# A change to a kernel

A Trainium2 kernel in Tile. Each change is traced through the code before it is run; then its result is given, and at the end why.

## The inputs

From the reference program:

~~~python
D_MODEL = 1024
BATCH = 1
SEQ = 1024
DEPTH = 1
HEAD_DIM = 64
BLOCK_Q = 128
N_SB_HEADS = 4
DIL_PATTERNS = ((128, 1), (512, 4), (2048, 16))
N_DIL_GROUPS = len(DIL_PATTERNS)
N_DIL_HEADS = 4
N_FOX_HEADS = 4
N_DIFF_HEADS = 4
DIFF_QK_DIM = HEAD_DIM // 2
N_BRANCH = 4
BRANCH_WIDTH = 4 * HEAD_DIM
D_FF = 4 * D_MODEL
RMS_EPS = 1e-6
N_ALIBI = N_DIL_GROUPS * N_DIL_HEADS + N_DIFF_HEADS
SB_W = N_SB_HEADS * HEAD_DIM
DIL_W = N_DIL_GROUPS * N_DIL_HEADS * HEAD_DIM
FOX_W = N_FOX_HEADS * HEAD_DIM
DIFF_QK_W = N_DIFF_HEADS * 2 * DIFF_QK_DIM
DIFF_V_W = N_DIFF_HEADS * HEAD_DIM
GATE_W = N_BRANCH * D_MODEL
SPLIT_SIZES = (SB_W,) * 3 + (DIL_W,) * 3 + (FOX_W,) * 3 + (N_FOX_HEADS,) + (DIFF_QK_W, DIFF_QK_W, DIFF_V_W) + (GATE_W,)
D_IN = sum(SPLIT_SIZES)
SPLIT_OFFSETS = tuple(sum(SPLIT_SIZES[:i + 1]) for i in range(len(SPLIT_SIZES) - 1))
kernel_name = 'hybrid_gated_four_mixer_decoder'
_drawn_inputs = setup_inputs
def setup_inputs(seed: int = 0) -> dict:
    key = jax.random.key(seed)
    ks = jax.random.split(key, 16)
    nrm = lambda k, shape, scale: jax.random.normal(k, shape, jnp.float32) * scale
    return {
        'x': nrm(ks[0], (BATCH, SEQ, D_MODEL), 1.0),
        'mix_norm_g': 1.0 + nrm(ks[1], (DEPTH, D_MODEL), 0.05),
        'w_in': nrm(ks[2], (DEPTH, D_MODEL, D_IN), D_MODEL ** -0.5),
        'b_forget': jax.random.uniform(ks[3], (DEPTH, N_FOX_HEADS), jnp.float32, 1.0, 4.0),
        'lambda_q1': nrm(ks[4], (DEPTH, DIFF_QK_DIM), 0.1),
        'lambda_k1': nrm(ks[5], (DEPTH, DIFF_QK_DIM), 0.1),
        'lambda_q2': nrm(ks[6], (DEPTH, DIFF_QK_DIM), 0.1),
        'lambda_k2': nrm(ks[7], (DEPTH, DIFF_QK_DIM), 0.1),
        'diff_norm_g': 1.0 + nrm(ks[8], (DEPTH, HEAD_DIM), 0.05),
        'w_branch': nrm(ks[9], (DEPTH, N_BRANCH, BRANCH_WIDTH, D_MODEL), BRANCH_WIDTH ** -0.5),
        'w_out': nrm(ks[10], (DEPTH, D_MODEL, D_MODEL), D_MODEL ** -0.5),
        'mlp_norm_g': 1.0 + nrm(ks[11], (DEPTH, D_MODEL), 0.05),
        'w_up': nrm(ks[12], (DEPTH, D_MODEL, D_FF), D_MODEL ** -0.5),
        'w_down': nrm(ks[13], (DEPTH, D_FF, D_MODEL), D_FF ** -0.5),
        'final_norm_g': 1.0 + nrm(ks[14], (D_MODEL,), 0.05),
    }
def setup_inputs(seed=0):
    import zlib
    import numpy as np
    out = dict(_drawn_inputs(seed))
    spreads = {}
    factors = {'lambda_k1': 3.351, 'lambda_q2': 6.506, 'lambda_k2': 6.227, 'diff_norm_g': 2.957}
    for name, (base, spread) in spreads.items():
        noise = np.random.default_rng([zlib.crc32(name.encode()), seed]).standard_normal(out[name].shape)
        drawn = base * np.exp(spread * noise) if base else spread * noise
        out[name] = __import__('jax').numpy.asarray(drawn.astype(out[name].dtype))
    for name, factor in factors.items():
        out[name] = (out[name] * factor).astype(out[name].dtype)
    return out
~~~

## The kernel

This version passes the check below. Parts that the changes do not touch are left out, as marked.

~~~python
import math
from contextlib import ExitStack
import numpy as np
import concourse.bass as bass
import concourse.tile as tile
from concourse import mybir
from concourse.masks import make_identity
from concourse._compat import with_exitstack
F32 = mybir.dt.float32
F32R = mybir.dt.float32r
BF16 = mybir.dt.bfloat16
I32 = mybir.dt.int32
# ... lines 13 to 15 left out
PSUM = bass.MemoryType.PSUM
DRAM = bass.MemoryType.DRAM
P = 128
T = 1024
D = 1024
NT = T // P
# ... lines 22 to 28 left out
DIF_Q, DIF_K, DIF_V = 3844, 4100, 4356
GATE = 4612
SLOPES = [float(np.float32(2.0 ** (-8.0 * j / 16))) for j in range(1, 17)]
DIL_SLOPES = (SLOPES[0:4], SLOPES[8:12], SLOPES[12:16])
# ... lines 33 to 42 stand in the diff
    ctx: ExitStack,
    tc: tile.TileContext,
    x: bass.AP,
    mix_norm_g: bass.AP,
# ... lines 47 to 61 left out
):
# ... lines 63 to 66 left out
    dram = ctx.enter_context(tc.tile_pool(name="dram", bufs=1, space=DRAM))
    const = ctx.enter_context(tc.tile_pool(name="const", bufs=1))
    wp = ctx.enter_context(tc.tile_pool(name="wp", bufs=1))
    small = ctx.enter_context(tc.tile_pool(name="small", bufs=1))
    ident = const.tile([P, P], F32, name="ident")
    make_identity(nc, ident)
    ident_b = const.tile([P, P], BF16, name="ident_b")
# ... lines 74 to 78 left out
    zero_col = const.tile([P, 1], F32, name="zero_col")
# ... lines 80 to 83 left out
    def nm(s):
        uid[0] += 1
        return f"{s}_{uid[0]}"
    def wpiece(src, shape):
        n = int(np.prod(shape))
        raw = wp.tile([P, 520], F32, tag="wr", bufs=NWR, name=nm("wr"))[:, :n]
        hi = wp.tile([P, 520], F32R, tag="wh", bufs=NWH, name=nm("wh"))[:, :n]
        lo = wp.tile([P, 520], F32R, tag="wl", bufs=NWH, name=nm("wl"))[:, :n]
        if len(shape) == 2:
            pat = "p (a b) -> p a b"
            nc.sync.dma_start(raw.rearrange(pat, a=shape[0]), src)
        else:
            pat = None
# ... lines 97 to 102 left out
    def wcols(w, off, n):
        kk = 512 // n if n <= 256 else 2
        kk = max(1, kk)
        res = []
# ... lines 107 to 113 left out
        for i, ((ah, al), (bh, bl)) in enumerate(pairs):
# ... lines 115 to 117 left out
    def evac_hi(o, i, scale=1.0):
        nc.scalar.activation(o, i, AF.Copy, scale=scale)
    def evac_lo(o, i, hi, scale=1.0):
# ... lines 121 to 130 left out
    def rms_rstd(xt, sq, n):
        ss = small.tile([P, 1], F32, tag="ss", bufs=4, name=nm("ss"))
        nc.scalar.activation(sq, xt, AF.Square, accum_out=ss)
        return rstd_of(ss, n)
    ys_d = [[dram.tile([P, T], F32, name=f"ys_{n}_{p}") for p in range(2)] for n in range(4)]
    dil_d = [[dram.tile([P, T], F32, name=f"dil_{g}_{p}") for p in range(2)] for g in range(3)]
# ... lines 137 to 139 left out
    cum_d = dram.tile([4, T], F32, name="cum")
    qk_d, v_d = {}, {}
    H = 512
    NH = NK // 2
    PRODUCTS = (("a11", "b11"), ("s2", "t2"), ("a12", "b21"), ("s1", "t1"), ("s3", "t3"), ("s4", "b22"),
# ... lines 145 to 149 left out
        o = [wp.tile([P, 520], F32R, tag=s, bufs=NWH, name=nm(s))[:, :H] for s in ("wh", "wl")]
# ... lines 151 to 153 left out
    hTp = hT_pool_c.enter_context(tc.tile_pool(name="hT", bufs=1, side="right", reuse_waits="tile"))
# ... lines 155 to 158 left out
    cq = small.tile([P, 4, NT], F32, name="cq")
# ... lines 160 to 164 left out
    with ExitStack() as pctx:
# ... lines 166 to 170 left out
        pr_ = pctx.enter_context(tc.tile_pool(name="pr", bufs=1, reuse_waits="tile"))
        def st_tile(n, dt=F32R):
            return pr_.tile([P, 2, H], dt, tag="st", bufs=5, name=nm(n))
        def v_out(key, b0, per, i, c0=0):
# ... lines 175 to 193 left out
        for key in ("fox", "dif", "dil0", "dil1", "dil2", "sb"):
            v_d[key] = [dram.tile([T, 4 * 64], F32, name=nm("v_d")) for _ in range(2)]
        with tc.tile_pool(name="p0", bufs=1, reuse_waits="tile") as p0:
# ... lines 197 to 243 left out
        pp = pctx.enter_context(tc.tile_pool(name="pp", bufs=1, reuse_waits="tile"))
        turn = [0]
# ... lines 246 to 255 left out
                        q = wp.tile([P, 520], F32, tag="wr", bufs=NWR, name=nm("wr"))[:, :H]
# ... lines 257 to 261 left out
        def seven(q, wide, out):
# ... lines 263 to 290 left out
            s1, s2 = [], []
            for s in lanes:
                s1.append(pp.tile([P, H], F32, tag="s", bufs=4, name=nm("s1")))
                s2.append(pp.tile([P, H], F32, tag="s", bufs=4, name=nm("s2")))
# ... lines 295 to 322 left out
        def out_qk(key, scale, dil):
            qk_d[key] = [dram.tile([2, P, T], F32, name=nm("qk_d")) for _ in range(2)]
            def f(c, th, lane, i):
                st = st_tile("qs")
                n = H // dil
                if dil == 1:
                    hi, lo, i_ = st[:, 0], st[:, 1], i
                else:
                    hi, lo = (st[:, s].rearrange("p (r n) -> p r n", r=dil) for s in range(2))
                    i_ = i.rearrange("p (n r) -> p r n", r=dil)
                sc = 1.0 if c else scale
                evac_hi(hi, i_, sc)
                evac_lo(lo, i_, hi, sc)
                d = qk_d[key][c]
                if dil == 1:
                    nc.scalar.dma_start(d[:, :, th * H:(th + 1) * H].rearrange("s p t -> p s t"), st.bitcast(F32))
                else:
                    for s, o in enumerate((hi, lo)):
                        nc.scalar.dma_start(
                            d[s].rearrange("p (r n) -> p r n", r=dil)[:, :, th * n:(th + 1) * n], o.bitcast(F32))
            return f
        def out_v(keys):
            def f(c, th, lane, i):
                v_out(keys[c], 4 * th + 2 * lane, 2, i)
            return f
        def out_gate(nds):
            def f(c, th, lane, i):
                if c == 0 and th == 0:
                    r = st_tile("gs", F32)[:, 0]
                    nc.scalar.copy(r, i)
                    i = r
                nc.scalar.dma_start(gl_d[nds[c]][:, th * H:(th + 1) * H], i)
            return f
        jobs = []
        for pr in range(2):
# ... lines 358 to 364 left out
        for name, qo, ko, scale in (("fox", FOX_Q, FOX_K, -0.125), ("sb", SB_Q, SB_K, 0.125)):
            for pr in range(2):
                jobs.append(((qo + pr * P, ko + pr * P), 0, out_qk((name, pr), scale, 1)))
        for _ in range(NG_PROJ):
            nds = (ahead.pop(0), ahead.pop(0))
            jobs.append(([gate_off(*nd) for nd in nds], 0, out_gate(nds)))
        nxt = load(jobs[0][0], jobs[0][1])
        for i, (offs, wide, out_) in enumerate(jobs):
            q = nxt
# ... lines 374 to 381 stand in the diff
        mask_sb = const.tile([P, P], BF16, name="mask_sb")
        nc.gpsimd.memset(mask_sb, 0.0)
        nc.gpsimd.affine_select(mask_sb, mask_sb, pattern=[[-1, P]], base=-1, channel_multiplier=1,
                                compare_op=ALU.is_ge, fill=-BIG)
        mask_fox = const.tile([P, P], BF16, name="mask_fox")
        nc.gpsimd.memset(mask_fox, 0.0)
        nc.gpsimd.affine_select(mask_fox, mask_fox, pattern=[[-1, P]], base=0, channel_multiplier=1,
                                compare_op=ALU.is_ge, fill=BIG)
        ones_blk_f = wp.tile([P, P], F32, tag="wr", bufs=NWR, name="ones_blk_f")
# ... lines 391 to 402 left out
        lam_in = wp.tile([P, 520], F32, tag="wr", bufs=NWR, name="lam_in")[:, :128].rearrange("p (a b) -> p a b", a=4)
# ... lines 404 to 412 left out
        neg_lam = const.tile([P, 1], F32, name="neg_lam")
# ... lines 414 to 421 left out
        dist = ap_.tile([P, T], F32, tag="s", bufs=NS, name="dist")
        nc.vector.tensor_copy(dist, di)
        nc.gpsimd.affine_select(dist, dist, pattern=[[-1, T]], base=896, channel_multiplier=1,
                                compare_op=ALU.is_ge, fill=BIG)
        dist_w = ap_.tile([P, 256], F32, name="dist_w")
        nc.gpsimd.affine_select(dist_w, dist[:, 768:1024], pattern=[[1, 256]], base=0, channel_multiplier=-1,
                                compare_op=ALU.is_ge, fill=BIG)
        dist_c = ap_.tile([P, P], F32, name="dist_c")
        par = ap_.tile([P, P], I32, tag="ptile", bufs=NPT, name="par")
# ... lines 431 to 476 stand in the diff
        def stat(n, w=1):
            return small.tile([P, w], F32, tag="st", bufs=24, name=nm(n))
        def qk_mm(ps, q, k, kl, qs, ks, stop=True):
            nc.tensor.matmul(ps, q[:, qs], k[:, ks], start=True, stop=False, skip_group_check=True)
            nc.tensor.matmul(ps, q[:, qs], kl[:, ks], start=False, stop=stop, skip_group_check=True)
        def pv(o_ps, groups):
            banks, cur, n = [], [], 0
            for g in groups:
                if n + len(g[2]) > 4:
                    banks.append(cur)
                    cur, n = [], 0
                cur.append(g)
                n += len(g[2])
            banks.append(cur)
            for bank in banks:
                n = sum(len(g[2]) for g in bank) * P
                ps = ps_t.tile([P, 512], F32, tag="t", name=nm("pt"))
                c = 0
                for g in bank:
                    for blk in g[2]:
                        nc.tensor.transpose(ps[:, c:c + P], blk, ident)
                        c += P
                hi = ap_.tile([P, 512], F32R, tag="ptile", bufs=NPT, name=nm("pth"))
                lo = ap_.tile([P, 512], F32R, tag="ptile", bufs=NPT, name=nm("ptl"))
                nc.scalar.copy(hi[:, :n], ps[:, :n])
                nc.vector.tensor_sub(lo[:, :n], ps[:, :n], hi[:, :n].bitcast(F32))
                c = 0
                for v, c0, blks, st, sp in bank:
                    w = len(blks) * P
                    nc.tensor.matmul(o_ps[:, c0:c0 + w], v, hi[:, c:c + w], start=st, stop=False,
                                     skip_group_check=True)
                    nc.tensor.matmul(o_ps[:, c0:c0 + w], v, lo[:, c:c + w], start=False, stop=sp,
                                     skip_group_check=True)
                    c += w
        def o_evac(o_ps, y, h, th, dil):
            tmp = ap_.tile([64, 512], F32, tag="ptile", bufs=NPT, name=nm("otmp"))
            nc.scalar.copy(tmp, o_ps[64:128])
            yr = y[64 * h:64 * h + 64]
            if dil == 1:
                nc.vector.tensor_add(yr[:, th * 512:(th + 1) * 512], o_ps[0:64], tmp)
            else:
                c = dil // 2
                yo = yr.rearrange("p (n r) -> p r n", r=dil)[:, th * c:(th + 1) * c, :]
                nc.vector.tensor_add(yo, o_ps[0:64].rearrange("p (r n) -> p r n", r=c),
                                     tmp.rearrange("p (r n) -> p r n", r=c))
        def chunks(w):
            if w <= 512:
# ... lines 524 to 534 stand in the diff
                else:
                    gr.append((v, c0, bl, kb == 0, False))
            pv(o_ps, gr)
        def y_tile():
            return ap_.tile([P, T], F32, tag="y", bufs=1, name=nm("y"))
        def gate_ahead(n, dm):
            ws = wcols(w_in, gate_off(n, dm), P)
            for th in range(2):
                sl = slice(th * 512, th * 512 + 512)
                ps = ps_lin.tile([P, 512], F32, tag="lin", name=nm("lg"))
                mm3(ps, [(ws[k], (hTh[:, k, sl], hTl[:, k, sl])) for k in range(NK)])
                g = wp.tile([P, 520], F32, tag="wr", bufs=NWR, name=nm("gs"))[:, :512]
# ... lines 547 to 581 stand in the diff
            fx = ap_.tile([P, 512], F32, tag="ptile", bufs=NPT, name="fx")
            t1, t2, t3, t4 = (fx[:, j * n:(j + 1) * n] for j in range(4))
            nc.scalar.activation(t1, f, AF.Abs)
            nc.scalar.activation(t1, t1, AF.Exp, scale=-1.0)
# ... lines 586 to 597 left out
            nc.vector.tensor_tensor_scan(cm, one_col[:n].to_broadcast([n, P]), ls, 0.0, op0=ALU.mult, op1=ALU.add)
            nc.tensor.matmul(ps[:n, P:P + 1], cmask, cm[:, P - 1:P], start=True, stop=True, skip_group_check=True)
            off = small.tile([n, 1], F32, name="off")
            nc.vector.tensor_copy(off, ps[:n, P:P + 1])
            nc.vector.tensor_scalar_add(cm, cm, off)
# ... lines 603 to 679 stand in the diff
                sl = slice(th * 512, th * 512 + 512)
                sq = s_tile("sq")[:, 0:512]
                sh = ap_.tile([P, 512], F32R, tag="ptile", bufs=NPT, name=nm("sh"))
                slo = ap_.tile([P, 512], F32R, tag="ptile", bufs=NPT, name=nm("slo"))
# ... lines 684 to 691 left out
                nc.scalar.activation(m, ps, AF.Identity, bias=eps_col)
                nc.scalar.activation(r0, m, AF.Ln)
                nc.scalar.activation(r0, r0, AF.Exp, scale=-0.5)
                nc.vector.tensor_mul(m, m, r0)
                nc.vector.tensor_mul(m, m, r0)
                nc.vector.tensor_scalar(m, m, -0.5, 1.5, op0=ALU.mult, op1=ALU.add)
# ... lines 698 to 744 stand in the diff
            sb = small.tile([64, P], F32, tag="stt", bufs=2, name=nm("stt"))
            nc.scalar.copy(sb, ps[:64, :P])
            nc.scalar.dma_start(st_d[g].rearrange("a h (b p) -> (a h b) p", p=P), sb)
        def dil_weights():
            raw, tok = s_tile("dwr")[0:32], s_tile("dwt")[0:32]
            mns, ls = [], []
            for kind, lst in ((0, mns), (1, ls)):
                for g, dil in enumerate(DILATION):
                    c = slice((3 * kind + g) * P, (3 * kind + g + 1) * P)
                    if g == 0:
                        nc.sync.dma_start(raw[:, c], st_d[g][kind].rearrange("h (b p) -> (h b) p", p=P))
                        lst.append(raw[:, c])
                        continue
                    for h in range(4):
                        nc.sync.dma_start(raw[8 * h:8 * h + 8, c].rearrange("b (r n) -> b r n", r=dil),
                                          st_d[g][kind][h].rearrange("(r b n) -> b r n", r=dil, b=NT))
                    nc.vector.tensor_copy(tok[:, c].rearrange("p (n r) -> p r n", r=dil),
                                          raw[:, c].rearrange("p (r n) -> p r n", r=dil))
                    lst.append(tok[:, c])
            mall = tok[:, 0:P]
            nc.vector.tensor_tensor(mall, mns[0], mns[1], op=ALU.min)
            nc.vector.tensor_tensor(mall, mall, mns[2], op=ALU.min)
            for g in range(3):
                nc.vector.tensor_sub(mns[g], mns[g], mall)
                nc.scalar.activation(mns[g], mns[g], AF.Exp, scale=-1.0)
                nc.vector.tensor_mul(ls[g], ls[g], mns[g])
            nc.vector.tensor_add(ls[0], ls[0], ls[1])
            nc.vector.tensor_add(ls[0], ls[0], ls[2])
            nc.vector.reciprocal(ls[1], ls[0])
# ... lines 774 to 817 stand in the diff
    psA = ctx.enter_context(tc.tile_pool(name="psA", bufs=4, space=PSUM, reuse_waits="tile"))
    psB = ctx.enter_context(tc.tile_pool(name="psB", bufs=4, space=PSUM, reuse_waits="tile"))
    m_ctx = ctx.enter_context(ExitStack())
    hT_pool_c.close()
    mp = m_ctx.enter_context(tc.tile_pool(name="mp", bufs=1, reuse_waits="tile"))
    mh, ml = ([mp.tile([P, NK, 512], F32R, name=f"m{s}_{th}") for th in range(2)] for s in "hl")
    with tc.tile_pool(name="gate", bufs=1, reuse_waits="tile") as gp:
# ... lines 825 to 856 left out
        def gate(n, dm):
            res = []
            for th in range(2):
                sl = slice(th * 512, th * 512 + 512)
                sg = gp.tile([P, 512], F32, tag="sg", bufs=8, name=nm("sg"))
# ... lines 862 to 868 left out
        nxt = gate(*seq[0])
        for i, (n, dm) in enumerate(seq):
            if i % NK == 0:
                ys = split_y(n)
            if i % 2 == 0:
                dp = dm - dm % 2
                bh, bl = wpiece(w_branch[n, :, dp * P:(dp + 2) * P].rearrange("(k p) c -> p k c", p=P), (2, 256))
            sgs = nxt
            if i + 1 < len(seq):
                nxt = gate(*seq[i + 1])
            for th in range(2):
                sl = slice(th * 512, th * 512 + 512)
                sg = sgs[th]
# ... lines 882 to 889 left out
                add = (nc.vector, nc.gpsimd)[th].tensor_add
# ... lines 891 to 901 left out
    h2a = h2a_c.enter_context(tc.tile_pool(name="h2a", bufs=1, reuse_waits="tile", side="right"))
    rw_c = ctx.enter_context(ExitStack())
    rwp = rw_c.enter_context(tc.tile_pool(name="rwp", bufs=1, reuse_waits="tile", side="right"))
    x1_c = ctx.enter_context(ExitStack())
    x1p = x1_c.enter_context(tc.tile_pool(name="x1p", bufs=1, reuse_waits="tile", side="right"))
    tb = {i: [h2a.tile([P, NH, H], F32R, name=f"{i}{s}") for s in "hl"] for i in ("b11", "b21")}
# ... lines 908 to 917 left out
        ss = small.tile([P, 1], F32, tag="ss", bufs=4, name=nm("ss"))
# ... lines 919 to 946 left out
        res = {}
        for n, k0, c0 in (("a11", 0, 0), ("a12", NH, 0), ("a22", NH, P), ("a21", 0, P)):
            src = w_up[k0 * P:(k0 + NH) * P, j * 256 + c0:j * 256 + c0 + P].rearrange("(k p) c -> p k c", p=P)
            if j == 0:
                q = wp.tile([P, 520], F32, tag="wr", bufs=NWR, name=nm("wr"))[:, :H]
# ... lines 952 to 956 left out
    q0 = load_pair(0)
# ... lines 958 to 960 left out
    upt = up_c.enter_context(tc.tile_pool(name="upt", bufs=1, reuse_waits="tile"))
    tb["b22"] = [upt.tile([P, NH, H], F32R, name=f"b22{s}") for s in "hl"]
    for i, m in (("t2", mh[0]), ("t1", ml[0]), ("t3", mh[1]), ("t4", ml[1])):
        tb[i] = [m[:, 0:NH], m[:, NH:NK]]
# ... lines 965 to 988 left out
    up_ = up_c.enter_context(tc.tile_pool(name="up", bufs=1, reuse_waits="tile"))
# ... lines 990 to 1048 left out
    pre = ctx.enter_context(tc.tile_pool(name="pre", bufs=1, reuse_waits="tile", side="right"))
    dn = ctx.enter_context(tc.tile_pool(name="dn", bufs=1, reuse_waits="tile"))
# ... lines 1051 to 1056 left out
            o = wp.tile([P, 520], F32, tag="wr", bufs=NWR, name=nm("br"))[:, :H]
# ... lines 1058 to 1082 left out
        a_, b_ = PRODUCTS[n]
# ... lines 1084 to 1089 left out
    def down(n, key, last, apart=0):
# ... lines 1091 to 1115 left out
        ss = small.tile([P, 1], F32, tag="ss", bufs=4, name=nm("ss"))
# ... lines 1117 to 1134 left out
    for t, ps in down(0, "x", False):
# ... lines 1136 to 1138 left out
    for t, ps in down(5, "z", True):
        add(t, 1, ps)
    for t, ps in down(2, "x", True):
# ... lines 1142 to 1145 left out
    for t, ps in down(4, "w", False):
        add(t + NH, 1, ps)
        early(t, 0)
    for t, ps in down(1, "y", False):
        nc.vector.tensor_add(us[t], ps, us[t])
        nc.gpsimd.tensor_add(x2[t + NH][:, lo_], x2[t + NH][:, lo_], us[t])
    for t, ps in down(3, "y", True):
# ... lines 1153 to 1156 left out
    for t, ps in down(6, "w", True, APART):
# ... lines 1158 to 1162 left out
def kernel(**inputs):
# ... lines 1164 to 1170 left out
    for name in _INS:
        a = _np.ascontiguousarray(inputs[name])
        arrays[f"in_{name}_dram"] = a
        args.append(nc.dram_tensor(f"in_{name}_dram", a.shape, _mybir.dt.from_np(a.dtype), kind="ExternalInput").ap())
# ... lines 1175 to 1182 left out
~~~

## The check

Each version is built for the chip and then run in the instruction-level simulator with its race detector on. The run must end, and the outputs must be finite and agree with the reference within bounds. A version can fail by a data race, a semaphore race, a deadlock, NaN or inf, wrong values, a read of memory that it has not written, or a refusal by the build. The simulator fills memory that was never written with NaN and refuses most reads of bytes that still belong to an earlier tile. Tile gives a tile its slot at its first write; tiles of one tag take their slots in the order in which the code first writes them, while other ready work may be reordered; a deadlock over slots is found when the kernel is built.

## Change 1, to the kernel above

~~~diff
--- before.py
+++ after.py
@@ -33,10 +33,10 @@
 DIF_SLOPES = SLOPES[4:8]
 DILATION = (1, 4, 8)
 NG_PROJ = 5
-N_GATE = (2, 3, 2, 3, 1, 0, 1, 0, 1, 1, 1, 1, 3, 3)
+N_GATE = (2, 2, 2, 2, 1, 0, 1, 0, 1, 0, 1, 0, 1, 0, 1, 0, 1, 1, 1, 1, 2, 1, 1, 0)
 EVAC_LEAD = 1000
 ORDER_N = (3, 2, 1, 0)
-NWR, NWH, NS, NPT, NQK = 4, 4, 5, 6, 8
+NWR, NWH, NS, NPT, NK_, NQ_ = 4, 4, 10, 8, 4, 4
 LAM_INIT = 0.8 - 0.6 * math.exp(0.0)
 @with_exitstack
 def kernel_body(
@@ -374,8 +374,8 @@
             nxt = load(jobs[i + 1][0], jobs[i + 1][1]) if i + 1 < len(jobs) else None
             seven(q, wide, out_)
     with ExitStack() as actx:
-        ps_lin = actx.enter_context(tc.tile_pool(name="ps_lin", bufs=3, space=PSUM))
-        ps_sc = actx.enter_context(tc.tile_pool(name="ps_sc", bufs=2, space=PSUM))
+        ps_lin = actx.enter_context(tc.tile_pool(name="ps_lin", bufs=2, space=PSUM))
+        ps_sc = actx.enter_context(tc.tile_pool(name="ps_sc", bufs=3, space=PSUM))
         ps_t = actx.enter_context(tc.tile_pool(name="ps_t", bufs=2, space=PSUM))
         ps_o = actx.enter_context(tc.tile_pool(name="ps_o", bufs=1, space=PSUM))
         ap_ = actx.enter_context(tc.tile_pool(name="att", bufs=1, reuse_waits="tile"))
@@ -431,46 +431,48 @@
         nc.vector.tensor_scalar(par, di[:, 768:896], 1, None, op0=ALU.bitwise_and)
         nc.vector.tensor_copy(dist_c, par)
         nc.vector.scalar_tensor_tensor(dist_c, dist_c, BIG, dist[:, 896:1024], op0=ALU.mult, op1=ALU.add)
-        def qk_tile(n):
-            return ap_.tile([P, T], F32R, tag="qk", bufs=NQK, name=nm(n))
-        kls = [[ap_.tile([P, T], F32R, name=f"kl_{i}{h}") for h in range(2)] for i in range(2)]
-        for i in range(2):
-            for h in range(2):
-                nc.gpsimd.memset(kls[i][h][64:128].bitcast(F32), 0.0)
+        state = {}
+        def next_q():
+            state["q"] = state["next"]() if state["next"] else None
+        kls = [ap_.tile([P, T], F32R, name=f"kl_{i}") for i in range(2)]
+        for kl in kls:
+            nc.gpsimd.memset(kl[64:128].bitcast(F32), 0.0)
+        turn = [0]
         def get(o, i):
             nc.sync.dma_start(o.bitcast(F32), i)
-        def load_qk(key, turn):
-            qd, kd = qk_d[key]
-            qs, ks = [], []
-            for h in range(2):
-                r = slice(64 * h, 64 * h + 64)
-                q, k, kl = qk_tile("q"), qk_tile("k"), kls[turn % 2][h]
-                get(k[0:64], kd[0, r])
-                get(k[64:128], kd[0, r])
-                get(kl[0:64], kd[1, r])
-                get(q[0:64], qd[0, r])
-                get(q[64:128], qd[1, r])
-                qs.append(q)
-                ks.append(k)
-            return qs, ks, kls[turn % 2]
-        def load_dif(pr, h):
-            res = []
-            for d, pat in zip(qk_d["dif", pr], ((0, 1, 0, 1), (0, 0, 1, 1))):
-                ms = []
-                for c in range(2):
-                    m = qk_tile("dm")
-                    r = slice(64 * h + 32 * c, 64 * h + 32 * c + 32)
-                    for j in range(4):
-                        get(m[32 * j:32 * j + 32], d[pat[j], r])
-                    ms.append(m)
-                res.append(ms)
-            return res
-        def load_v(key, p, dil=1):
-            vt = ap_.tile([P, NT, 2, P], F32R, tag="v", bufs=2, name=nm("v"))
+        def k_tile():
+            return ap_.tile([P, T], F32R, tag="k", bufs=NK_, name=nm("k"))
+        def q_tile():
+            return ap_.tile([P, 512], F32R, tag="q", bufs=NQ_, name=nm("q"))
+        def load_k(key, h):
+            turn[0] += 1
+            kd = qk_d[key][1]
+            r = slice(64 * h, 64 * h + 64)
+            k, kl = k_tile(), kls[turn[0] % 2]
+            get(k[0:64], kd[0, r])
+            get(k[64:128], kd[0, r])
+            get(kl[0:64], kd[1, r])
+            return k, kl
+        def load_q(key, h, th):
+            q = q_tile()
+            for s in range(2):
+                get(q[64 * s:64 * s + 64], qk_d[key][0][s, 64 * h:64 * h + 64, th * H:(th + 1) * H])
+            return q
+        def load_dif(pr, h, c, th=None):
+            r = slice(64 * h + 32 * c, 64 * h + 32 * c + 32)
+            if th is None:
+                m, pat, d, ts_ = k_tile(), (0, 0, 1, 1), qk_d["dif", pr][1], slice(0, T)
+            else:
+                m, pat, d, ts_ = q_tile(), (0, 1, 0, 1), qk_d["dif", pr][0], slice(th * H, (th + 1) * H)
+            for j in range(4):
+                get(m[32 * j:32 * j + 32], d[pat[j], r, ts_])
+            return m
+        def load_v(key, p, h, dil=1):
+            vt = ap_.tile([P, NT, P], F32R, tag="v", bufs=2, name=nm("v"))
             m = T // dil // P
             for r in range(dil):
-                get(vt[:, r * m:(r + 1) * m].rearrange("p b h d -> p b (h d)"),
-                    v_d[key][p].rearrange("(b p r) c -> r p b c", r=dil, p=P)[r])
+                get(vt[:, r * m:(r + 1) * m],
+                    v_d[key][p].rearrange("(b p r) c -> r p b c", r=dil, p=P)[r, :, :, h * P:(h + 1) * P])
             return vt
         def s_tile(n):
             return ap_.tile([P, T + 8], F32, tag="s", bufs=NS, name=nm(n))
@@ -524,11 +526,11 @@
                 return [(0, w)]
             a = 512 if w - 512 >= 256 else 384
             return [(0, a), (a, w - a)]
-        def causal_pv(o_ps, vt, h, qt, ps_):
+        def causal_pv(o_ps, vt, qt, ps_):
             c0 = (qt % 2) * 256
             gr = []
             for kb in range(2 * qt + 2):
-                v = vt[:, kb, h]
+                v = vt[:, kb]
                 bl = [p[:, kb * P:(kb + 1) * P] for p in ps_]
                 if kb == 2 * qt + 1:
                     gr.append((v, c0 + P, bl[1:], False, True))
@@ -547,35 +549,38 @@
                 with tc.high_priority(offset=EVAC_LEAD):
                     nc.scalar.copy(g, ps)
                 nc.scalar.dma_start(gl_d[n, dm][:, th * 512:th * 512 + 512], g)
-        def attend_sb(pr, q, k, kl, vt):
-            y = y_tile()
-            for h in range(2):
-                for th in range(2):
-                    o_ps = ps_o.tile([P, 512], F32, tag="o", name=nm("o"))
-                    for qt in (2 * th, 2 * th + 1):
-                        rows = []
-                        for i in (2 * qt, 2 * qt + 1):
-                            w = (i + 1) * P
-                            sg, kp = s_tile("sg"), s_tile("kp")
-                            nc.gpsimd.memset(kp[:, w:w + 1], 1.0)
-                            ch = chunks(w)
-                            for c, n in ch:
-                                ps = ps_sc.tile([P, 512], F32, tag="sc", name=nm("sc"))[:, :n]
-                                last = c + n == w
-                                qk_mm(ps, q[h], k[h], kl[h], slice(i * P, i * P + P), slice(c, c + n), not last)
-                                if last:
-                                    nc.tensor.matmul(ps[:, n - P:n], ident_b, mask_sb, start=False, stop=True,
-                                                     skip_group_check=True)
-                                nc.scalar.activation(kp[:, c:c + n], ps, AF.Sigmoid, scale=-1.0)
-                                nc.scalar.activation(sg[:, c:c + n], ps, AF.Sigmoid)
-                            nc.vector.tensor_tensor_scan(kp[:, 0:w][:, ::-1], kp[:, 0:w][:, ::-1],
-                                                         zero_col.to_broadcast([P, w]), 1.0,
-                                                         op0=ALU.mult, op1=ALU.add)
-                            nc.vector.tensor_mul(sg[:, :w], sg[:, :w], kp[:, 1:w + 1])
-                            rows.append(sg)
-                        causal_pv(o_ps, vt, h, qt, rows)
-                    o_evac(o_ps, y, h, th, 1)
-            nc.scalar.dma_start(ys_d[0][pr], y)
+        def attend_sb(pr, h, q0, k, kl, vt, y):
+            q = q0
+            for th in range(2):
+                if th:
+                    q = load_q(("sb", pr), h, 1)
+                    next_q()
+                o_ps = ps_o.tile([P, 512], F32, tag="o", name=nm("o"))
+                for qt in (2 * th, 2 * th + 1):
+                    rows = []
+                    for i in (2 * qt, 2 * qt + 1):
+                        w = (i + 1) * P
+                        sg, kp = s_tile("sg"), s_tile("kp")
+                        nc.gpsimd.memset(kp[:, w:w + 1], 1.0)
+                        ch = chunks(w)
+                        for c, n in ch:
+                            ps = ps_sc.tile([P, 512], F32, tag="sc", name=nm("sc"))[:, :n]
+                            last = c + n == w
+                            qk_mm(ps, q, k, kl, slice(i % 4 * P, i % 4 * P + P), slice(c, c + n), not last)
+                            if last:
+                                nc.tensor.matmul(ps[:, n - P:n], ident_b, mask_sb, start=False, stop=True,
+                                                 skip_group_check=True)
+                            nc.scalar.activation(kp[:, c:c + n], ps, AF.Sigmoid, scale=-1.0)
+                            nc.scalar.activation(sg[:, c:c + n], ps, AF.Sigmoid)
+                        nc.vector.tensor_tensor_scan(kp[:, 0:w][:, ::-1], kp[:, 0:w][:, ::-1],
+                                                     zero_col.to_broadcast([P, w]), 1.0,
+                                                     op0=ALU.mult, op1=ALU.add)
+                        nc.vector.tensor_mul(sg[:, :w], sg[:, :w], kp[:, 1:w + 1])
+                        rows.append(sg)
+                    causal_pv(o_ps, vt, qt, rows)
+                o_evac(o_ps, y, h, th, 1)
+            if h:
+                nc.scalar.dma_start(ys_d[0][pr], y)
         def fox_cum(fl, cq):
             n = 32
             f = fl.rearrange("p h b -> p (h b)")
@@ -603,77 +608,82 @@
             nc.scalar.dma_start(cum_d.rearrange("h (b p) -> (h b) p", p=P), cm)
             nc.tensor.transpose(ps[:, 256:256 + n], cm, ident[:n, :n])
             nc.vector.tensor_scalar_mul(cq.rearrange("p h b -> p (h b)"), ps[:, 256:256 + n], -1.0)
-        def attend_fox(pr, q, k, kl, vt, cq):
-            y = y_tile()
-            for h in range(2):
-                hh = 2 * pr + h
-                row = ap_.tile([P, T], F32, tag="s", bufs=NS, name=nm("cr"))
-                nc.sync.dma_start(row, cum_d[hh:hh + 1, :].to_broadcast([P, T]))
-                for th in range(2):
-                    o_ps = ps_o.tile([P, 512], F32, tag="o", name=nm("o"))
-                    for qt in (2 * th, 2 * th + 1):
-                        rows = []
-                        for i in (2 * qt, 2 * qt + 1):
-                            w = (i + 1) * P
+        def attend_fox(pr, h, q0, k, kl, vt, y):
+            q = q0
+            hh = 2 * pr + h
+            row = ap_.tile([P, T], F32, tag="s", bufs=NS, name=nm("cr"))
+            nc.sync.dma_start(row, cum_d[hh:hh + 1, :].to_broadcast([P, T]))
+            for th in range(2):
+                if th:
+                    q = load_q(("fox", pr), h, 1)
+                    next_q()
+                o_ps = ps_o.tile([P, 512], F32, tag="o", name=nm("o"))
+                for qt in (2 * th, 2 * th + 1):
+                    rows = []
+                    for i in (2 * qt, 2 * qt + 1):
+                        w = (i + 1) * P
+                        s = s_tile("s")
+                        mn = stat("mn", 2)
+                        nc.gpsimd.tensor_scalar(s[:, :w], row[:, :w], 1.0, cq[:, hh, i:i + 1],
+                                                op0=ALU.mult, op1=ALU.add)
+                        for ci, (c, n) in enumerate(chunks(w)):
+                            ps = ps_sc.tile([P, 512], F32, tag="sc", name=nm("sc"))[:, :n]
+                            last = c + n == w
+                            qk_mm(ps, q, k, kl, slice(i % 4 * P, i % 4 * P + P), slice(c, c + n), not last)
+                            if last:
+                                nc.tensor.matmul(ps[:, n - P:n], ident_b, mask_fox, start=False, stop=True,
+                                                 skip_group_check=True)
+                            nc.vector.tensor_tensor_reduce(s[:, c:c + n], ps, s[:, c:c + n], 1.0,
+                                                           3e38 if ci == 0 else mn[:, 0:1],
+                                                           op0=ALU.add, op1=ALU.min, accum_out=mn[:, ci:ci + 1])
+                        l, r = stat("l"), stat("r")
+                        nc.scalar.activation(s[:, :w], s[:, :w], AF.Exp, scale=-1.0, bias=mn[:, ci:ci + 1],
+                                             accum_out=l)
+                        nc.vector.reciprocal(r, l)
+                        nc.gpsimd.tensor_scalar(s[:, :w], s[:, :w], r, 1.0, op0=ALU.mult, op1=ALU.mult)
+                        rows.append(s)
+                    causal_pv(o_ps, vt, qt, rows)
+                o_evac(o_ps, y, h, th, 1)
+            if h:
+                nc.scalar.dma_start(ys_d[2][pr], y)
+        def attend_diff(pr, h, qs, ks, vt, y):
+            bias = ap_.tile([P, T], F32, tag="s", bufs=NS, name=nm("tb"))
+            nc.vector.tensor_scalar_mul(bias, dist, DIF_SLOPES[2 * pr + h])
+            for th in range(2):
+                if th:
+                    qs = [load_dif(pr, h, c, 1) for c in range(2)]
+                    next_q()
+                o_ps = ps_o.tile([P, 512], F32, tag="o", name=nm("o"))
+                for qt in (2 * th, 2 * th + 1):
+                    rows = []
+                    for i in (2 * qt, 2 * qt + 1):
+                        w = (i + 1) * P
+                        b0 = 896 - i * P
+                        ss, rr = [], []
+                        for c2 in range(2):
+                            q, k = qs[c2], ks[c2]
                             s = s_tile("s")
                             mn = stat("mn", 2)
-                            nc.gpsimd.tensor_scalar(s[:, :w], row[:, :w], 1.0, cq[:, hh, i:i + 1],
-                                                    op0=ALU.mult, op1=ALU.add)
                             for ci, (c, n) in enumerate(chunks(w)):
                                 ps = ps_sc.tile([P, 512], F32, tag="sc", name=nm("sc"))[:, :n]
-                                last = c + n == w
-                                qk_mm(ps, q[h], k[h], kl[h], slice(i * P, i * P + P), slice(c, c + n), not last)
-                                if last:
-                                    nc.tensor.matmul(ps[:, n - P:n], ident_b, mask_fox, start=False, stop=True,
-                                                     skip_group_check=True)
-                                nc.vector.tensor_tensor_reduce(s[:, c:c + n], ps, s[:, c:c + n], 1.0,
+                                nc.tensor.matmul(ps, q[:, i % 4 * P:i % 4 * P + P], k[:, c:c + n], start=True, stop=True)
+                                nc.vector.tensor_tensor_reduce(s[:, c:c + n], ps, bias[:, b0 + c:b0 + c + n], 1.0,
                                                                3e38 if ci == 0 else mn[:, 0:1],
-                                                               op0=ALU.add, op1=ALU.min, accum_out=mn[:, ci:ci + 1])
+                                                               op0=ALU.add, op1=ALU.min,
+                                                               accum_out=mn[:, ci:ci + 1])
                             l, r = stat("l"), stat("r")
-                            nc.scalar.activation(s[:, :w], s[:, :w], AF.Exp, scale=-1.0, bias=mn[:, ci:ci + 1],
-                                                 accum_out=l)
+                            nc.scalar.activation(s[:, :w], s[:, :w], AF.Exp, scale=-1.0,
+                                                 bias=mn[:, ci:ci + 1], accum_out=l)
                             nc.vector.reciprocal(r, l)
-                            nc.gpsimd.tensor_scalar(s[:, :w], s[:, :w], r, 1.0, op0=ALU.mult, op1=ALU.mult)
-                            rows.append(s)
-                        causal_pv(o_ps, vt, h, qt, rows)
-                    o_evac(o_ps, y, h, th, 1)
-            nc.scalar.dma_start(ys_d[2][pr], y)
-        def attend_diff(pr, h, qs, ks, vt, y):
-            for h in (h,):
-                bias = ap_.tile([P, T], F32, tag="s", bufs=NS, name=nm("tb"))
-                nc.vector.tensor_scalar_mul(bias, dist, DIF_SLOPES[2 * pr + h])
-                for th in range(2):
-                    o_ps = ps_o.tile([P, 512], F32, tag="o", name=nm("o"))
-                    for qt in (2 * th, 2 * th + 1):
-                        rows = []
-                        for i in (2 * qt, 2 * qt + 1):
-                            w = (i + 1) * P
-                            b0 = 896 - i * P
-                            ss, rr = [], []
-                            for c2 in range(2):
-                                q, k = qs[c2], ks[c2]
-                                s = s_tile("s")
-                                mn = stat("mn", 2)
-                                for ci, (c, n) in enumerate(chunks(w)):
-                                    ps = ps_sc.tile([P, 512], F32, tag="sc", name=nm("sc"))[:, :n]
-                                    nc.tensor.matmul(ps, q[:, i * P:i * P + P], k[:, c:c + n], start=True, stop=True)
-                                    nc.vector.tensor_tensor_reduce(s[:, c:c + n], ps, bias[:, b0 + c:b0 + c + n], 1.0,
-                                                                   3e38 if ci == 0 else mn[:, 0:1],
-                                                                   op0=ALU.add, op1=ALU.min,
-                                                                   accum_out=mn[:, ci:ci + 1])
-                                l, r = stat("l"), stat("r")
-                                nc.scalar.activation(s[:, :w], s[:, :w], AF.Exp, scale=-1.0,
-                                                     bias=mn[:, ci:ci + 1], accum_out=l)
-                                nc.vector.reciprocal(r, l)
-                                ss.append(s)
-                                rr.append(r)
-                            nc.gpsimd.tensor_scalar(ss[1][:, :w], ss[1][:, :w], rr[1], neg_lam,
-                                                    op0=ALU.mult, op1=ALU.mult)
-                            nc.vector.scalar_tensor_tensor(ss[0][:, :w], ss[0][:, :w], rr[0], ss[1][:, :w],
-                                                           op0=ALU.mult, op1=ALU.add)
-                            rows.append(ss[0])
-                        causal_pv(o_ps, vt, h, qt, rows)
-                    o_evac(o_ps, y, h, th, 1)
+                            ss.append(s)
+                            rr.append(r)
+                        nc.gpsimd.tensor_scalar(ss[1][:, :w], ss[1][:, :w], rr[1], neg_lam,
+                                                op0=ALU.mult, op1=ALU.mult)
+                        nc.vector.scalar_tensor_tensor(ss[0][:, :w], ss[0][:, :w], rr[0], ss[1][:, :w],
+                                                       op0=ALU.mult, op1=ALU.add)
+                        rows.append(ss[0])
+                    causal_pv(o_ps, vt, qt, rows)
+                o_evac(o_ps, y, h, th, 1)
             if h == 0:
                 return
             for th in range(2):
@@ -698,47 +708,50 @@
                 nc.vector.tensor_mul(m, m, r0)
                 nc.vector.scalar_tensor_tensor(y[:, sl], y[:, sl], dg_col, m, op0=ALU.mult, op1=ALU.mult)
             nc.scalar.dma_start(ys_d[3][pr], y)
-        def attend_dil(g, pr, q, k, kl, vt, mnl):
+        def attend_dil(g, pr, h, q0, k, kl, vt, mnl, y):
             dil = DILATION[g]
-            y = y_tile()
-            for h in range(2):
-                hh = 2 * pr + h
-                slope = DIL_SLOPES[g][hh] * dil
-                wd = P if g == 2 else 256
-                bias = ap_.tile([P, 256], F32, tag="dbias", bufs=2, name=nm("db"))[:, :wd]
-                nc.vector.tensor_scalar_mul(bias, dist_c if g == 2 else dist_w, slope)
-                for th in range(2):
-                    o_ps = ps_o.tile([P, 512], F32, tag="o", name=nm("o"))
-                    for qt in (2 * th, 2 * th + 1):
-                        s2 = s_tile("s")
-                        c0 = (qt % 2) * 256
-                        bl = []
-                        for j in range(2):
-                            i = 2 * qt + j
-                            if g == 2 or (g == 0 and i == 0) or (g == 1 and j == 0):
-                                n = P
-                            else:
-                                n = 256
-                            k0 = (i + 1) * P - n
-                            s = s2[:, j * 256:j * 256 + n]
-                            ps = ps_sc.tile([P, 512], F32, tag="sc", name=nm("sc"))[:, :n]
-                            qk_mm(ps, q[h], k[h], kl[h], slice(i * P, i * P + P), slice(k0, k0 + n))
-                            mn, l = mnl[:, 0, hh, i:i + 1], mnl[:, 1, hh, i:i + 1]
-                            nc.vector.tensor_tensor_reduce(s, ps, bias[:, wd - n:wd], 1.0, 3e38,
-                                                           op0=ALU.add, op1=ALU.min, accum_out=mn)
-                            nc.scalar.activation(s, s, AF.Exp, scale=-1.0, bias=mn, accum_out=l)
-                            bl.append([s[:, c * P:(c + 1) * P] for c in range(n // P)])
-                        i = 2 * qt
-                        if g == 2:
-                            gr = [(vt[:, i, h], c0, bl[0], True, True), (vt[:, i + 1, h], c0 + P, bl[1], True, True)]
+            q = q0
+            hh = 2 * pr + h
+            slope = DIL_SLOPES[g][hh] * dil
+            wd = P if g == 2 else 256
+            bias = ap_.tile([P, 256], F32, tag="dbias", bufs=2, name=nm("db"))[:, :wd]
+            nc.vector.tensor_scalar_mul(bias, dist_c if g == 2 else dist_w, slope)
+            for th in range(2):
+                if th:
+                    q = load_q((f"dil{g}", pr), h, 1)
+                    next_q()
+                o_ps = ps_o.tile([P, 512], F32, tag="o", name=nm("o"))
+                for qt in (2 * th, 2 * th + 1):
+                    s2 = s_tile("s")
+                    c0 = (qt % 2) * 256
+                    bl = []
+                    for j in range(2):
+                        i = 2 * qt + j
+                        if g == 2 or (g == 0 and i == 0) or (g == 1 and j == 0):
+                            n = P
                         else:
-                            gr = [(vt[:, i, h], c0, [bl[0][-1], bl[1][0]], True, False)]
-                            if len(bl[0]) > 1:
-                                gr.append((vt[:, i - 1, h], c0, [bl[0][0]], False, False))
-                            gr.append((vt[:, i + 1, h], c0 + P, [bl[1][1]], False, True))
-                        pv(o_ps, gr)
-                    o_evac(o_ps, y, h, th, dil)
-            nc.scalar.dma_start(dil_d[g][pr], y)
+                            n = 256
+                        k0 = (i + 1) * P - n
+                        s = s2[:, j * 256:j * 256 + n]
+                        ps = ps_sc.tile([P, 512], F32, tag="sc", name=nm("sc"))[:, :n]
+                        qk_mm(ps, q, k, kl, slice(i % 4 * P, i % 4 * P + P), slice(k0, k0 + n))
+                        mn, l = mnl[:, 0, hh, i:i + 1], mnl[:, 1, hh, i:i + 1]
+                        nc.vector.tensor_tensor_reduce(s, ps, bias[:, wd - n:wd], 1.0, 3e38,
+                                                       op0=ALU.add, op1=ALU.min, accum_out=mn)
+                        nc.scalar.activation(s, s, AF.Exp, scale=-1.0, bias=mn, accum_out=l)
+                        bl.append([s[:, c * P:(c + 1) * P] for c in range(n // P)])
+                    i = 2 * qt
+                    if g == 2:
+                        gr = [(vt[:, i], c0, bl[0], True, True), (vt[:, i + 1], c0 + P, bl[1], True, True)]
+                    else:
+                        gr = [(vt[:, i], c0, [bl[0][-1], bl[1][0]], True, False)]
+                        if len(bl[0]) > 1:
+                            gr.append((vt[:, i - 1], c0, [bl[0][0]], False, False))
+                        gr.append((vt[:, i + 1], c0 + P, [bl[1][1]], False, True))
+                    pv(o_ps, gr)
+                o_evac(o_ps, y, h, th, dil)
+            if h:
+                nc.scalar.dma_start(dil_d[g][pr], y)
         def dil_stats(g, mnl):
             ps = ps_t.tile([P, 512], F32, tag="t", name=nm("stp"))
             nc.tensor.transpose(ps[:64, :P], mnl.rearrange("p a h b -> p (a h b)"), ident)
@@ -774,44 +787,46 @@
             for g in range(3):
                 nc.vector.tensor_mul(mns[g], mns[g], ls[1])
                 nc.scalar.dma_start(dw_d[g].rearrange("h (b p) -> (h b) p", p=P), mns[g])
-        state = {}
+        def y_of(h):
+            if h == 0:
+                state["y"] = y_tile()
+            return state["y"]
         def unit_diff(pr, h):
-            if h == 0:
-                state["v"] = load_v("dif", pr)
-            v = state["v"]
-            qs, ks = load_dif(pr, h)
-            def a_():
-                if h == 0:
-                    state["yd"] = y_tile()
-                attend_diff(pr, h, qs, ks, v, state["yd"])
-            return a_
-        def unit_dil(g, pr):
-            if pr == 0:
+            ks = [load_dif(pr, h, c) for c in range(2)]
+            v = load_v("dif", pr, h)
+            return (lambda: [load_dif(pr, h, c, 0) for c in range(2)],
+                    lambda q: attend_diff(pr, h, q, ks, v, y_of(h)))
+        def unit_dil(g, pr, h):
+            if (pr, h) == (0, 0):
                 state["mnl"] = small.tile([P, 2, 4, NT], F32, tag="mnl", bufs=2, name=nm("mnl"))
             mnl = state["mnl"]
-            v = load_v(f"dil{g}", pr, DILATION[g])
-            q, k, kl = load_qk((f"dil{g}", pr), pr)
-            def a_():
-                attend_dil(g, pr, q, k, kl, v, mnl)
-                if pr == 1:
+            key = (f"dil{g}", pr)
+            k, kl = load_k(key, h)
+            v = load_v(f"dil{g}", pr, h, DILATION[g])
+            def a_(q):
+                attend_dil(g, pr, h, q, k, kl, v, mnl, y_of(h))
+                if (pr, h) == (1, 1):
                     dil_stats(g, mnl)
-                if (g, pr) == (2, 1):
-                    dil_weights()
-            return a_
-        def unit_causal(key, f, pr, *a):
-            v = load_v(key, pr)
-            q, k, kl = load_qk((key, pr), pr)
-            return lambda: f(pr, q, k, kl, v, *a)
-        units = [lambda pr=pr, h=h: unit_diff(pr, h) for pr in range(2) for h in range(2)]
-        units += [lambda pr=pr, g=g: unit_dil(g, pr) for g in range(3) for pr in range(2)]
-        units += [lambda pr=pr: unit_causal("fox", attend_fox, pr, cq) for pr in range(2)]
-        units += [lambda pr=pr: unit_causal("sb", attend_sb, pr) for pr in range(2)]
+                    if g == 2:
+                        dil_weights()
+            return lambda: load_q(key, h, 0), a_
+        def unit_causal(name, f, pr, h):
+            k, kl = load_k((name, pr), h)
+            v = load_v(name, pr, h)
+            return lambda: load_q((name, pr), h, 0), lambda q: f(pr, h, q, k, kl, v, y_of(h))
+        heads = [(pr, h) for pr in range(2) for h in range(2)]
+        units = [lambda a=a: unit_diff(*a) for a in heads]
+        units += [lambda a=a, g=g: unit_dil(g, *a) for g in range(3) for a in heads]
+        units += [lambda a=a: unit_causal("fox", attend_fox, *a) for a in heads]
+        units += [lambda a=a: unit_causal("sb", attend_sb, *a) for a in heads]
         nxt = units[0]()
+        state["q"] = nxt[0]()
         fox_cum(fl, cq)
         for i in range(len(units)):
             cur = nxt
             nxt = units[i + 1]() if i + 1 < len(units) else None
-            cur()
+            state["next"] = nxt[0] if nxt else None
+            cur[1](state["q"])
             for _ in range(N_GATE[i]):
                 gate_ahead(*ahead.pop(0))
         assert not ahead
~~~

### Trace

1. The hunks, in order.
 (a) `N_GATE` becomes 24 entries. `NQK` goes; `NS` 5→10, `NPT` 6→8, `NK_, NQ_` = 4, 4.
 (b) PSUM: `ps_lin` 3→2, `ps_sc` 2→3.
 (c) Loaders: tag "qk" splits into "k" [P,1024] and "q" [P,512]. `kls` shrinks from four tiles to two, `load_v` loads one head, and `state`, `next_q` and a rebound `turn` appear.
 (d) `causal_pv` indexes `vt[:, kb]`.
 (e) `attend_sb`, `attend_fox`, `attend_diff` and `attend_dil` handle one head, reload q at th=1 and take `y` as an argument.
 (f) Units are one per head, each returning a (q loader, body) pair. The driver uses `state["q"]` and `state["next"]`.

2. Counts. There are 4 diff, 12 dilated, 4 fox and 4 sb units, 24 in all, so `N_GATE[23]` exists. Its sum is 8 + 2 + 2 + 2 + 4 (entries 16 to 19) + 4 (entries 20 to 23) = 22. The old sum is 2+3+2+3+1+0+1+0+1+1+1+1+3+3 = 22. `ahead.pop(0)` therefore runs as often as before, and `assert not ahead` holds just as it did.

3. PSUM banks: 2+3+2+1 = 8, against 3+2+2+1 = 8 before. Does anything hold three "lin" tiles at once? `gate_ahead` holds one, and copies it out before the next th. Left-out lines (the norm in `attend_diff`, for one) cannot be read. The printed users need one at a time.

4. SBUF bytes per partition in the att pool.
 Tag "s": 1032*4 = 4128, five more tiles, +20640. "ptile": 2*2048 = +4096.
 "qk" was 8*4096 = 32768; "k" and "q" are 16384 + 8192 = 24576, so −8192. `kls`: 16384→8192, −8192. "v": 2*8192→2*4096, −8192.
 Net +160 bytes. The Trainium skill's page on SBUF gives about 208 KiB usable, 212992 bytes. The visible large pieces are: wp 3*4*2080 = 24960; hT (two [P,8,1024] fp32 tiles, if the hidden lines are as their uses suggest) 65536; att 41280+16384+24576+8192+8192+4096+1024+512+2048 = 106304. That is 196800. An `di` of 4096 with its own slot gives 200896, with const and small on top, mostly tiles of 32 to 512 bytes. The total cannot be closed exactly from the printed lines, yet 12 KB remains for those two pools and the growth is 160 bytes.

5. The q handoff. Before the loop, `nxt = units[0]()` and `state["q"] = nxt[0]()` load both c tiles of diff (0,0) at th=0.
 Trip 0: `nxt` is unit 1, `state["next"]` is its loader, and `cur[1](state["q"])` passes the already evaluated list. At th=1 the body loads its own second half, then `next_q()` replaces `state["q"]`. The local `q` or `qs` is unaffected.
 Trip 4, the first dilated unit, receives what unit 3 loaded through `lambda: load_q(key, h, 0)`, a single tile, which is what `attend_dil` expects. Trip 23: `state["next"]` is None, so `state["q"]` becomes None and nobody reads it.
 In `return lambda: ..., lambda q: ...` the comma ends the first lambda, giving a pair. The loop lambdas bind `a=a, g=g`.

6. Tag "q" slots, four of them. In a diff unit q0 occupies slots 0 and 1, and the th=1 loads take 2 and 3. `next_q` then needs 0 and 1 back. Is that a cycle? The last readers of q0 are the th=0 matmuls, written before both loads. Those matmuls depend on k, q0, `bias` and earlier DMAs only, so a sync-queue DMA waiting for them blocks nothing they need. The next unit repeats this with the pairs in the same roles. Single-tile units use fewer.

7. Tag "k", four slots: a diff unit holds 2 and the prefetched one 2. Unit i+1's loads come after unit i−1's body in program order, so its released slots are what they wait for. Tag "v", two slots: one for i, one for i+1, by the same argument.

8. Shared `kls`. Could unit i+1's prefetch overwrite kl under unit i? `turn[0] += 1` runs once per `load_k`: dilated unit 4 uses index 1, unit 5 index 0, unit 6 index 1. Unit 6's load is traced after unit 4's body and before unit 5's, so it waits for unit 4's readers while unit 5 reads index 0. Rows 64:128 are zeroed once, and only rows 0:64 are rewritten. All bytes are written before use. The earlier `turn = [0]` belongs to projection code already traced; rebinding it disturbs no traced instruction.

9. Contents of q. `load_q` puts `qk_d[key][0][s, 64h:64h+64, th*H:(th+1)*H]` at rows 64s, the hi and lo rows as before. Query block i lies at column i*128 of T. For th=1, i = 4..7, and `i % 4 * P` gives 0, 128, 256, 384 in a half starting at 512, so i=5 reads column 640, which is 5*128. Dilated tensors are stored already permuted along T, so the same split holds.
 `load_dif`: q keeps pattern (0,1,0,1) from element 0, k keeps (0,0,1,1) from element 1. `th=0` is not None, so it takes the q branch. Four 32-row pieces fill 128 rows.

10. Contents of v. `v_d` rows are 256 wide; the old tile split them as h, 128. Columns `h*P:(h+1)*P` are that same head. For dil=8, m=1: destination `vt[:, r:r+1]` is [128,1,128] and the source [r] is [128,1,128]. For dil=1 both are [128,8,128]. `vt[:, i-1]` in `attend_dil` is reached only when `len(bl[0]) > 1`, so i is at least 2.

11. The y tile, one slot. `y_of(0)` makes it inside the body and `y_of(1)` returns the same one. Head 0 evacuates into rows 0:64, head 1 into 64:128, and the store sits under `if h:`. The lookahead never calls `y_of`, so the stored tile is whole and a pair's second head never sees a newer one. `attend_diff` returns at h=0 before its norm, as before.

12. Other state. `mnl` is made at (0,0) and captured locally. While unit (g,1,1) runs, `state["mnl"]` already belongs to g+1, yet `a_` uses its own name. Stats at (1,1) follow all four heads; each head fills its `hh` column for i = 0..7, so the transpose in `dil_stats` reads written data. `dil_weights` runs once, after g=2's stats. `cq` in `attend_fox` is now the outer tile, filled by `fox_cum` before any fox body.

13. Tag "s" live set. In diff: `dist`, `bias`, and at most three or four row tiles, well under 10. In sb: two rows of sg and kp, four tiles. In fox: `row` plus two. More slots create no new wait. The remaining engine operations have their old operands, with q's width and slice start and v's indexing changed.

14. Weighing. No race, deadlock, wrong index or unwritten read was found. The riskiest new access is the prefetch into the alternating `kls[turn[0] % 2]`, closed by the once-per-`load_k` increment and by each load following the body of its previous user. Residual doubt lies in the unprinted space total and in unprinted users of the renamed tags. The forecast is that the version passes.

Verdict before the run: it passes the check (chance of passing: 86 in 100).

### Result

The version passed the check.

## Why change 1 passed

A near version deadlocked:

~~~text
DeadlockException: Deadlock detected!
Tile db_1496_7084 (needed by I-7085, InstTensorScalarPtr from kernel.py::712) is waiting for a slot of tag 'dbias' of pool 'att' (bufs=2); all of that tag's slots are held by db_1419_6767, db_1462_6959.
Tile q_853_4884 (needed by I-4885, InstDMACopy from kernel.py::439) is waiting for a slot of tag 'q' of pool 'att' (bufs=3); all of that tag's slots are held by q_796_4743, q_797_4748, q_852_4879.
Tile k_945_5224 (needed by I-5225, InstDMACopy from kernel.py::439) is waiting for a slot of tag 'k' of pool 'att' (bufs=4); all of that tag's slots are held by k_789_4688, k_790_4693, k_794_4733, k_795_4738.
[cut]
~~~

From that version to this one (the hunks that bear on the fault; 6 others are left out):

~~~diff
--- before.py
+++ after.py
@@ -37,5 +37,5 @@
 EVAC_LEAD = 1000
 ORDER_N = (3, 2, 1, 0)
-NWR, NWH, NS, NPT, NK_, NQ_ = 4, 4, 10, 8, 4, 3
+NWR, NWH, NS, NPT, NK_, NQ_ = 4, 4, 10, 8, 4, 4
 LAM_INIT = 0.8 - 0.6 * math.exp(0.0)
 @with_exitstack
@@ -432,4 +432,7 @@
         nc.vector.tensor_copy(dist_c, par)
         nc.vector.scalar_tensor_tensor(dist_c, dist_c, BIG, dist[:, 896:1024], op0=ALU.mult, op1=ALU.add)
+        state = {}
+        def next_q():
+            state["q"] = state["next"]() if state["next"] else None
         kls = [ap_.tile([P, T], F32R, name=f"kl_{i}") for i in range(2)]
         for kl in kls:
@@ -648,4 +653,5 @@
                 if th:
                     qs = [load_dif(pr, h, c, 1) for c in range(2)]
+                    next_q()
                 o_ps = ps_o.tile([P, 512], F32, tag="o", name=nm("o"))
                 for qt in (2 * th, 2 * th + 1):
@@ -788,7 +794,7 @@
         def unit_diff(pr, h):
             ks = [load_dif(pr, h, c) for c in range(2)]
-            qs = [load_dif(pr, h, c, 0) for c in range(2)]
             v = load_v("dif", pr, h)
-            return lambda: attend_diff(pr, h, qs, ks, v, y_of(h))
+            return (lambda: [load_dif(pr, h, c, 0) for c in range(2)],
+                    lambda q: attend_diff(pr, h, q, ks, v, y_of(h)))
         def unit_dil(g, pr, h):
             if (pr, h) == (0, 0):
@@ -817,9 +821,11 @@
         units += [lambda a=a: unit_causal("sb", attend_sb, *a) for a in heads]
         nxt = units[0]()
+        state["q"] = nxt[0]()
         fox_cum(fl, cq)
         for i in range(len(units)):
             cur = nxt
             nxt = units[i + 1]() if i + 1 < len(units) else None
-            cur()
+            state["next"] = nxt[0] if nxt else None
+            cur[1](state["q"])
             for _ in range(N_GATE[i]):
                 gate_ahead(*ahead.pop(0))
~~~

The easiest place to break was the q lookahead in the diff units. By the `nm` counter, the held `q_796` and `q_797` are unit 1's th=0 tiles: `qs = [load_dif(pr, h, c, 0) for c in range(2)]` ran right after `k_794` and `k_795`, before unit 0's body. `q_852` and `q_853` are then unit 0's own th=1 loads. With `NQ_` at 3, `q_853` finds its slots held by two tiles for the later unit and by its own partner. Unit 0 needs `q_853` to finish. Unit 1, whose reads would free `q_796`, stands behind unit 0: those reads are score matmuls that write "sc" tiles, and tiles of one tag take their slots in first-write order. `k_945`, a later unit's load, finds the k slots held by units 0 and 1; that wait and the `dbias` one are likely consequences.

In the passing version `qs = [load_dif(pr, h, c, 1) for c in range(2)]` comes first and `next_q()` after it, so first-write order follows use order. The lookahead waits only on tiles that the current unit or an earlier one will release. `NQ_` is also 4, enough for two pairs. Which of the two edits suffices alone is not run.

The deciding rule, slots given in first-write order and a cycle found at build, is a stated rule of the check. The message gives the holders.

On a chip. No chip run of this version is shown, and a pass in the simulator leaves that open.

The trace in hindsight. Step 6 decided it: current half first, then `next_q`, with four slots. One claim there is false: the th=0 matmuls "depend on k, q0, `bias` and earlier DMAs only". `bias` is an operand of `tensor_tensor_reduce`, not of the matmul, and the matmuls also need `ps_sc` slots (3), which those reduces free. The reduces in turn need s slots, freed through `causal_pv`. None of that waits for the new q loads, so the conclusion stands. Step 14 ranks `kls` as the riskiest access, while the near run broke on tag "q". The sums of 22 gates, 8 banks, +160 bytes and 200896 bytes recount correctly. The pass settles the space total and the two-slot `ps_lin`, which the trace left open over left-out lines.

To carry over. When a prefetch shares a small slot tag with loads that the current unit still has to make, list the tag's first writes in order. Check that no tile the current unit needs waits for a slot held by a tile that only a later unit reads.
